# A change to a kernel

A Trainium2 kernel in raw Bass. Each change is traced through the code before it is run; then its result is given, and at the end why.

## The inputs

From the reference program:

~~~python
D_MODEL = 2048
BATCH = 1
SEQ = 256
DEPTH = 2
N_MEM = 256
EPS = 1e-6
SC_WIDTH = 1024
SC_KERNEL = 3
SSD_HEADS = 32
SSD_HEAD_DIM = 64
SSD_WIDTH = SSD_HEADS * SSD_HEAD_DIM
SSD_STATE = 128
SSD_GROUPS = 4
SSD_CONV = 4
SSD_CHUNK = 128
SSD_CONV_DIM = SSD_WIDTH + 2 * SSD_GROUPS * SSD_STATE
DT_MIN = 0.001
DT_MAX = 0.1
MLA_HEADS = 16
MLA_Q_RANK = 768
MLA_KV_RANK = 512
MLA_NOPE = 128
MLA_ROPE = 64
MLA_V = 128
MLA_WIDTH = MLA_HEADS * MLA_V
ROPE_THETA = 10000.0
Q_BLOCK = 128
MEM_HEADS = 4
MEM_HEAD_DIM = 128
MEM_WIDTH = MEM_HEADS * MEM_HEAD_DIM
EVEN_SPLITS = (SC_WIDTH, SC_WIDTH, SC_WIDTH, SC_WIDTH,
               SSD_WIDTH, SSD_CONV_DIM, SSD_HEADS, MEM_WIDTH, MEM_WIDTH)
EVEN_IN = sum(EVEN_SPLITS)
EVEN_OUT = SC_WIDTH + SSD_WIDTH + MEM_WIDTH
ODD_SPLITS = (MLA_Q_RANK, MLA_KV_RANK, MLA_ROPE, MLA_WIDTH, MEM_WIDTH, MEM_WIDTH)
ODD_IN = sum(ODD_SPLITS)
ODD_OUT = MLA_WIDTH + MEM_WIDTH
DEPTH_2 = 1
CHUNK = 64
N_MIXERS = 4
D_FF = 4 * D_MODEL
LRU_C = 8.0
def setup_inputs(seed=0):
    out = dict(first_inputs(seed))
    for name, value in second_inputs(seed + 1).items():
        if name != "x":
            out[name + "_2"] = value
    return out
def setup_inputs(seed=0):
    import zlib
    import numpy as np
    out = dict(_drawn_inputs(seed))
    spreads = {}
    factors = {'mem_norm_w': 8.0,
     'ssd_conv_b': 4.463,
     'norm1_w': 4.374,
     'mla_q_norm_w': 8.0,
     'mla_kv_norm_w': 6.811,
     'norm2_2': 3.304,
     'final_norm_2': 2.883,
     'ret_gn_gain_2': 5.112}
    for name, (base, spread) in spreads.items():
        noise = np.random.default_rng([zlib.crc32(name.encode()), seed]).standard_normal(out[name].shape)
        drawn = base * np.exp(spread * noise) if base else spread * noise
        out[name] = __import__('jax').numpy.asarray(drawn.astype(out[name].dtype))
    for name, factor in factors.items():
        out[name] = (out[name] * factor).astype(out[name].dtype)
    return out
~~~

## The kernel

This version passes the check below. Parts that the changes do not touch are left out, as marked.

~~~python
from contextlib import ExitStack
import numpy as np
import concourse.bass as bass
from concourse import mybir
P = 128
T = 256
D = 2048
EPS = 1e-6
AHEAD = 2
HALF = 8
F32 = mybir.dt.float32
F32R = mybir.dt.float32r
# ... lines 13 to 66 left out
class Count:
    def __init__(self, first, per=0, i=0):
        self.first, self.per, self.i = first, per, i
    def __call__(self, j, lead=0):
        return self.i * self.per + (self.first + j + lead)
    def slot(self, j, n):
        assert self.per % n == 0
        return (self.first + j) % n
    def half(self, j, h, lead=0):
        return self.i * (2 * self.per) + (2 * (self.first + j) + h + 1 + lead)
    def filled(self, j):
        assert self.per % 4 == 0
        return self.i * (self.per * 4) + 16 * ((self.first + j) // 4 + 1)
def build(nc, streams, w_dt, vecs, consts, mla_mask, ret_tab, ret_decay, pos, x, mem, out):
    ctx = ExitStack()
    with ctx:
        def sb(name, shape, dt=F32):
            return ctx.enter_context(nc.sbuf_tensor(name, shape, dt))
        def sem(name):
            return ctx.enter_context(nc.semaphore(name))
        NB = 2
        raw = sb("raw", [P, 4, 16, 128])
        w_hi = sb("w_hi", [P, 4, 8, 128], F32R)
        w_lo = sb("w_lo", [P, 4, 8, 128], F32R)
        hs = sb("hs", [P, 16, 2, T], F32R)
# ... lines 92 to 94 left out
        kv = sb("kv", [P, 2048])
        half = sb("half", [P, NB, T])
# ... lines 97 to 100 left out
        GEN = 4610
        gen = sb("gen", [P, GEN])
        pj = ctx.enter_context(nc.psum_tensor("pj", [P, 2, 512], F32))
        mx = ctx.enter_context(nc.psum_tensor("mx", [P, 6, 512], F32))
        cum_rows = nc.dram_tensor("cum_rows", [64, P], F32).ap()
        kv_spill = nc.dram_tensor("kv_spill", [2, P, 2048], F32).ap()
        x_spill = nc.dram_tensor("x_spill", [P, 16 * T], F32).ap()
        gain_spill = nc.dram_tensor("gain_spill", [1, D], F32).ap()
        ident, ones, upto, after = (con[:, CONST[n][0]:CONST[n][1]] for n in ("ident", "ones", "upto", "after"))
        keys = kv[:, 0:1024].rearrange("p (n t) -> p n t", n=4)
        values = kv[:, 1024:2048].rearrange("p (m c) -> p m c", m=2)
        xflat = xT[:].rearrange("p a b -> p (a b)")
# ... lines 113 to 115 left out
        def carve(start, sizes):
            views, at = [], start
            for n in sizes:
                if at < GEN and at + n > GEN:
                    at = GEN
                views.append(gen[:, at:at + n] if at + n <= GEN else xflat[:, at - GEN:at - GEN + n])
                at += n
            assert at <= GEN + 16 * T, at
            return views
# ... lines 125 to 160 left out
        split_ready = sem("weights_split_ready")
        half_started = sem("half_started")
        output_ready = sem("output_ready")
        half_copied = sem("half_copied")
        evacuated = sem("evacuated")
# ... lines 166 to 181 left out
        S = {n: sem(n) for n in names}
# ... lines 183 to 194 left out
        NORM = {"ssd": 0, "b_latent": 4, "q": 5, "kv": 6, "b_final": 7, "b_ret": 8, "ret_a": 9, "ret_b": 13, "b_mlp": 17}
# ... lines 196 to 227 left out
        em2, em3, sz_, em0, em1, xdt0, xdt1 = carve(GEN, [512, 512, 1024, 512, 512, 512, 512])
# ... lines 229 to 235 left out
        ssq = xflat[:, 3072:4096].rearrange("p (a t) -> p a t", a=4)
        cosT, sinT, krA, krB, latr = carve(0, [256, 256, 256, 256, 2560])
        lraw = latr.rearrange("p (a t) -> p a t", a=10)
        lnv, lny, lnt, lrstd = carve(3584, [256] * 4)
        mq_m, mz_m, mt_m, qsq_, p_m, pt_m = carve(GEN, [512, 512, 512, 512, 1024, 1024])
# ... lines 241 to 249 stand in the diff
        o_r = kv[:, 0:1024].rearrange("p (a t) -> p a t", a=4)
        vrow_r = kv[:, 1024:2048].rearrange("p (k c) -> p k c", k=2)
# ... lines 252 to 254 left out
        up_t = [kv[:, 256 * k:256 * k + 256] for k in range(4)]
        up_v, up_y, up_n, rstd_sq = (kv[:, 256 * k:256 * k + 256] for k in range(4, 8))
        gain_row, fin_junk = xflat[:, 0:2048], [xflat[:, 2048:2560], xflat[:, 2560:3072]]
        fin_sum, fin = small[:, 0:8], small[:, 16:24]
        @block.sync
        def _(sp):
            def load(name, i, j, reused=True):
# ... lines 262 to 264 left out
                if reused:
                    sp.wait_ge(split_ready, c.half(j - 4, 1))
# ... lines 267 to 302 left out
        def _(pool):
            pool.nop().then_inc(S["kv_free"], 1)
            def spill(i):
                pool.wait_ge(evacuated, outputs("mem", i)(5, 1 + NB))
                pool.wait_ge(S["keys_ready"], i * 1 + 1)
                pool.dma_start(kv_spill[i], kv[:]).then_inc(S["kv_spilled"], 16)
# ... lines 309 to 316 left out
            pool.dma_start(x_spill[:, 0:2048], xflat[:, 0:2048]).then_inc(S["x_spilled"], 16)
# ... lines 318 to 320 left out
            pool.dma_start(x_spill[:, 2048:], xflat[:, 2048:]).then_inc(S["x_spilled"], 16)
# ... lines 322 to 344 left out
            pool.dma_start(xflat[:, 0:2048], x_spill[:, 0:2048]).then_inc(S["x_loaded"], 16)
            pool.wait_ge(S["x_loaded"], 16)
            pool.wait_ge(S["y_ssd"], 16)
            pool.dma_start(xflat[:, 2048:], x_spill[:, 2048:]).then_inc(S["x_loaded"], 16)
            pool.wait_ge(S["y_mem"], 4)
            pool.dma_start(kv[:], kv_spill[0]).then_inc(S["kv_loaded"], 16)
            pool.dma_start(pos_i, pos).then_inc(S["pos_loaded"], 16)
            pool.wait_ge(S["h_ready"], 16)
            pool.dma_start(x_spill, xflat).then_inc(S["x_spilled"], 16)
            pool.wait_ge(S["x_spilled"], 48)
            pool.wait_ge(S["mem_scores"], 8)
            pool.dma_start(mask, mla_mask).then_inc(S["mask_loaded"], 16)
            def mla_body(i):
                pool.wait_ge(evacuated, outputs("mla", i)(2, 1 + NB))
                for h in range(4):
                    a, b = 32 * h, 32 * (h ^ 1)
                    ins = nc.gpsimd.tensor_tensor(qro[a:a + 32], qr[b:b + 32], sinT[b:b + 32], ALU.mult)
# ... lines 362 to 372 stand in the diff
            with pool.Fori(1, last) as h:
                pool.wait_ge(S["decay_used"], h * 1)
# ... lines 375 to 383 left out
        def _(act):
            A = nc.scalar.activation
            def split(name, i, j, h):
                it = part(name, i, j, h)
                if it:
                    c, p, s, a, b = it
                    act.wait_ge(loaded[c.slot(p, 4)], c.filled(p))
                    if h == 0 or (name in ("out0", "out1") and j % 2 == 0) or (name, j) == ("mla", 6) or (by_rows(name, j) and j != 7):
                        act.wait_ge(half_started, c.half(p - 2, h, 1))
                    w, hi, lo = weights(name, i, j + AHEAD, c, p, s, h, a, b)
                    A(hi, w, ACT.Copy).then_inc(hi_ready, 1)
            def copy_half(name, i, o, weight=1):
                c = outputs(name, i)
                act.wait_ge(output_ready, c(o, 1))
                A(half[:, c.slot(o, NB)], pj[:, c.slot(o, NB), 0:T], ACT.Copy).then_inc(half_copied, weight)
            def rows_out(name, i, r, dst, scale=1.0, sums=None):
                O = outputs(name, i)
                act.wait_ge(output_ready, O(4 + r, 1))
                A(dst, pj[:, O.slot(4 + r, NB)], ACT.Copy, scale=scale, accum_out=sums).then_inc(half_copied, 1)
# ... lines 403 to 420 left out
            def hi_columns(g, dst, w):
                act.wait_ge(S["transposed"], g + 1)
                for u in range(2):
                    c = 2 * g + u
                    A(dst[:, c, 0], mx[:, g % 6, T * u:T * (u + 1)], ACT.Copy, scale=V(w, c)).then_inc(S["part_hi"], 1)
            def first_split(s):
                if s % 2 == 0:
                    act.wait_ge(loaded[s // 2], 16)
                A(w_hi[:, s], raw[:, s // 2, HALF * (s % 2):HALF * (s % 2) + HALF], ACT.Copy).then_inc(hi_ready, 1)
# ... lines 430 to 435 left out
            def mem_body(i):
                for j in range(8):
# ... lines 438 to 457 left out
                    for c in H0.get((i, j), ()):
                        act.wait_ge(S["x_normed"], c + 1)
                        A(hs[:, c, 0], x_norm[:, c], ACT.Copy).then_inc(S["x_hi"], 1)
                    if i == 1 and j == 0:
                        act.dma_start(wdt[:], w_dt).then_inc(S["wdt_loaded"], 16)
                    if i == 1 and j == 4:
                        act.wait_ge(S["wdt_loaded"], 16)
                        A(wd[:, :, 0:32], wdt[:], ACT.Copy).then_inc(S["dt_split"], 1)
# ... lines 466 to 477 left out
            A(dtl[0:64], mx[0:64, 1], ACT.Copy).then_inc(S["dt_copied"], 1)
            def gate_out_body(i):
                for j in range(4):
                    if i == 1 and j == 2:
                        act.wait_ge(S["dte_logits"], 1)
                        A(cum_out, mx[0:64, 2, 0:128], ACT.Copy).then_inc(S["cum_ready"], 1)
# ... lines 484 to 526 left out
            def ssd_body(i):
                O = outputs("ssd", i)
                M = Count(0, 1, i)
                for j in range(12):
                    if j == 6:
                        act.wait_ge(S["cb_ready"], i * 1 + 1)
                        A(brow, mx[:, 0, 256:384], ACT.Copy).then_inc(S["brow_ready"], 1)
                        act.wait_ge(S["mem_pt"], M(0, 1))
                        A(pt_s, mx[:, 4], ACT.Copy).then_inc(S["mem_pt_copied"], 1)
# ... lines 536 to 559 left out
                    if j == 10:
                        act.wait_ge(S["state_ready"], i * 1 + 1)
                        A(state, mx[:, 5], ACT.Copy).then_inc(S["state_copied"], 1)
# ... lines 563 to 579 left out
                for n in range(4):
                    act.wait_ge(S["ssd_y"], i * 4 + n + 1)
                    A(ys[:, i * 4 + 4 + n, 0], xs[:, n], ACT.Copy).then_inc(S["y_ssd_hi"], 1)
# ... lines 583 to 585 left out
            def lat_squares(k, dst, c, n):
                act.wait_ge(S["latent_ready"], k)
                A(dst, lraw[:, c:c + n], ACT.Square).then_inc(S["latent_squares"], 1)
            def lat_high(k, c, n):
                act.wait_ge(S["lat_scaled"], k)
                for t in range(c, c + n):
                    A(lat[:, t, 0], lraw[:, t], ACT.Copy, scale=V("kv_norm", t)).then_inc(S["lat_hi"], 1)
            def latent_q():
                for j in range(6):
# ... lines 595 to 600 left out
                    if j == 0:
                        rsqrt(NORM["b_latent"] + 1, nv, ny)
# ... lines 603 to 609 left out
            def latent_kv():
                for j in range(5):
                    if j == 4:
                        lat_squares(4, kvsq, 0, 4)
                    split("latent_kv", 0, j, 0)
                    if j == 1:
# ... lines 616 to 634 stand in the diff
                            for q in range(2):
                                A(p_m[:, 512 * u + T * q:512 * u + T * q + T], mx[:, u, T * q:T * q + T], ACT.Exp,
# ... lines 637 to 643 stand in the diff
                    copy_half(name, 0, j)
                    split(name, 0, j, 1)
                    if i == 0 and j == 2:
                        rsqrt(NORM["q"] + 1, lnv, lny)
                    if i == 1 and j == 0:
                        rsqrt(NORM["kv"] + 1, lnv, lny)
# ... lines 650 to 652 left out
                A(mt_m, mz_m, ACT.Tanh, scale=0.5).then_inc(S["mz_tanh"], 1)
            latent_q()
            act.wait_ge(S["kv_loaded"], 16)
            memq_body(0)
            latent_kv()
            memq_body(1)
# ... lines 659 to 665 stand in the diff
                        for u in range(2):
                            for q, a, b in ((0, 0, 128), (1, 128, 384)):
                                k = 2 * u + q
                                e = s_[:, 384 * u + a:384 * u + b]
# ... lines 670 to 679 left out
                    if j == 4:
                        act.wait_ge(output_ready, O(5, 1))
                        A(vrow_, pj[:, O.slot(5, NB)], ACT.Copy).then_inc(half_copied, 1)
# ... lines 683 to 685 left out
                    if j == 7:
                        act.wait_ge(S["mla_pt"], i * 1 + 1)
                        A(pt_.rearrange("p (u c) -> p u c", u=2), mx[:, 3:5, 0:384],
                          ACT.Copy).then_inc(S["mla_pt_copied"], 1)
# ... lines 690 to 696 left out
            def ret_body(name, first):
                def body(i, opening=False):
                    O = outputs(name, i)
                    for j in range(12):
                        if j == 9:
# ... lines 702 to 704 left out
                            A(kv[:, 0:1024], o_psum, ACT.Copy).then_inc(S["ret_o"], 1)
# ... lines 706 to 713 left out
                        if j == 11:
                            act.wait_ge(S["ret_gated"], i * 1 + (first + 1))
                            A(ys[:, bass.ds(i * 4, 3)][:, :, 0], o_r[:, 0:3], ACT.Copy).then_inc(S["ret_hi"], 1)
# ... lines 717 to 734 left out
            for b in range(FF_BLOCKS):
                def up_body(i, opening=False):
                    for j in range(4):
# ... lines 738 to 742 left out
                        if b == 0 and j in (1, 2):
                            act.wait_ge(S["rows_turned"], i * 2 + j)
                            A(fin_part(i, j - 1), mx[:, 1 + j], ACT.Copy).then_inc(S["rows_copied"], 1)
# ... lines 746 to 772 left out
                def fin_scale(r, n):
                    w = rows[:, r, 512 * n:512 * n + 512]
                    A(w, w, ACT.Copy, scale=fin[:, 2 + r:3 + r]).then_inc(S["fin_act"], 1)
# ... lines 776 to 780 left out
        def _(dve):
            v = nc.vector
            TT, TS, STT = v.tensor_tensor, v.tensor_scalar, v.scalar_tensor_tensor
            def split(name, i, j, h):
                it = part(name, i, j, h)
                if it:
                    c, p, s, a, b = it
                    dve.wait_ge(hi_ready, c.half(p, h))
                    w, hi, lo = weights(name, i, j + AHEAD, c, p, s, h, a, b)
                    TT(lo, w, hi.bitcast(F32), ALU.subtract).then_inc(split_ready, 1)
            def evac(name, i, o, dst, weight=1, scale=None, via=None):
# ... lines 792 to 794 left out
                if scale is None:
                    TT(dst, pj[:, k, T:2 * T], half[:, k], ALU.add).then_inc(evacuated, weight)
                else:
# ... lines 798 to 800 left out
                    TT(dst, via, scale, ALU.mult).then_inc(evacuated, weight)
# ... lines 802 to 835 left out
            def lo_columns(g, dst, w):
                for u in range(2):
                    c = 2 * g + u
                    dve.wait_ge(S["part_hi"], 2 * g + 2)
                    STT(out=dst[:, c, 1], in0=mx[:, g % 6, T * u:T * u + T], scalar=V(w, c),
                        in1=dst[:, c, 0].bitcast(F32), op0=ALU.mult, op1=ALU.subtract).then_inc(S["part_taken"], 1)
            def first_split(s):
                dve.wait_ge(hi_ready, s + 1)
                TT(w_lo[:, s], raw[:, s // 2, HALF * (s % 2):HALF * (s % 2) + HALF], w_hi[:, s].bitcast(F32),
                   ALU.subtract).then_inc(split_ready, 1)
# ... lines 846 to 1025 left out
            def softmax_shift(M, heads, scores):
                for u in range(heads):
                    dve.wait_ge(S["mem_scores"], M(u, 1))
                    v.reduce_max(mstat[:, 4 * u:4 * u + 2], scores(u).rearrange("p (q k) -> p q k", q=2), AX.X)
                    dve.drain()
                    TS(mstat[:, 4 * u:4 * u + 2], mstat[:, 4 * u:4 * u + 2], -MEM_SCALE, None,
                       ALU.mult).then_inc(S["mem_shift"], 1)
            def softmax_scale(M, heads, probs):
                for u in range(heads):
                    dve.wait_ge(S["mem_probs"], M(u, 1))
                    v.reciprocal(mstat[:, 4 * u + 2:4 * u + 4], mstat[:, 4 * u + 2:4 * u + 4])
                    dve.drain()
                    for q in range(2):
                        ins = TS(probs[u][:, T * q:T * q + T], probs[u][:, T * q:T * q + T],
                                 mstat[:, 4 * u + 2 + q:4 * u + 3 + q], None, ALU.mult)
                    ins.then_inc(S["mem_scaled_probs"], 1)
# ... lines 1042 to 1044 left out
            def ssd_body(i):
                w0 = VEC["ssd_conv"][0]
                M = Count(0, 1, i)
# ... lines 1048 to 1060 left out
                def silu(n):
                    dve.wait_ge(S["conv_tanh"], i * 6 + (n + 1))
                    dst = (bT, cT, xs[:, 0], xs[:, 1], xs[:, 2], xs[:, 3])[n]
# ... lines 1064 to 1077 left out
                for j in range(12):
# ... lines 1079 to 1091 left out
                    if j == 8:
                        dve.wait_ge(S["mem_pv"], M(0, 1))
# ... lines 1094 to 1160 left out
            dve.wait_ge(S["x_loaded"], 16)
# ... lines 1162 to 1190 left out
            def latent_q():
                for j in range(6):
                    split("latent_q", 0, j, 0)
                    if j == 0:
                        inverse_rms(NORM["b_latent"] + 1, 0, D, nv, ny, nt, rstd[:, 0:T])
                    evac("latent_q", 0, j, lraw[:, 4 + j], scale=rstd[:, 0:T], via=(krA, krB)[j % 2])
                    if j % 2:
                        dve.drain().then_inc(S["latent_ready"], 1)
                    split("latent_q", 0, j, 1)
                    angles(j)
# ... lines 1201 to 1211 stand in the diff
                dve.drain()
                v.tensor_copy(krB[64:128], krA[64:128])
                v.memset(krB[0:64], 0.0)
                dve.drain()
# ... lines 1216 to 1224 stand in the diff
                        dve.drain()
                        TT(kvsq[:, 0], kvsq[:, 0], kvsq[:, 1], ALU.add)
                        dve.drain().then_inc(S["latent_sums"], 1)
                    evac("latent_kv", 0, j, lraw[:, j] if j < 4 else krA, scale=rstd[:, 0:T])
# ... lines 1229 to 1236 stand in the diff
            def lat_low(k, c, n):
                for t in range(n):
                    dve.wait_ge(S["lat_hi"], k + t + 1)
                    STT(out=lat[:, c + t, 1], in0=lraw[:, c + t], scalar=V("kv_norm", c + t),
                        in1=lat[:, c + t, 0].bitcast(F32), op0=ALU.mult, op1=ALU.subtract).then_inc(S["lat_ready"], 1)
            def lat_root(k):
                dve.wait_ge(S["rsqrt_ready"], k)
                newton(lnv, lny, lnt, lrstd)
            def mem_gate(i):
                M = Count(4, 2, i)
                dve.wait_ge(S["mz_tanh"], i * 1 + 5)
# ... lines 1248 to 1254 stand in the diff
                      ).then_inc(S["y_mem"], 2)
            def memq_body(i):
# ... lines 1257 to 1264 stand in the diff
                    if i == 0 and j == 0:
                        dve.wait_ge(S["latent_squares"], 3)
                        TT(qsq[0], qsq[0], qsq[1], ALU.add)
                        dve.drain()
                        TT(qsq[0][:, 0], qsq[0][:, 0], qsq[0][:, 1], ALU.add)
# ... lines 1270 to 1290 stand in the diff
            memq_body(1)
            dve.wait_ge(S["mask_loaded"], 16)
            s3 = s_.rearrange("p (u c) -> p u c", u=2)
            def mla_gate(i):
                dve.wait_ge(S["mla_tanh"], i * 1)
                STT(out=zz_, in0=zt_, scalar=1.0, in1=zz_, op0=ALU.add, op1=ALU.mult)
                dve.drain()
                dve.wait_ge(S["mla_pv"], i * 1)
                STT(out=zt_, in0=mx[:, 5], scalar=0.5, in1=zz_, op0=ALU.mult, op1=ALU.mult)
                yy = ys[:, bass.ds(i * 2 + 2, 2)]
                hi_lo((yy[:, :, 0], yy[:, :, 1]), zt_.rearrange("p (u t) -> p u t", u=2)).then_inc(S["y_mla"], 1)
            def mla_body(i, opening=False):
                for j in range(8):
                    if j == 5:
                        if not opening:
                            mla_gate(i)
                        dve.wait_ge(S["mla_scores"], i * 1 + 1)
                        TT(s3, mx[:, 0:2, 0:384], mask.unsqueeze(1).to_broadcast([P, 2, 384]), ALU.add)
                        dve.drain()
                        pm = pstat[:, 0:4].rearrange("p (u q) -> p u q", u=2)
                        v.reduce_max(pm[:, :, 0], s3[:, :, 0:128], AX.X)
# ... lines 1312 to 1319 stand in the diff
                        dve.drain()
                        for u in range(2):
                            for q, a, b in ((0, 0, 128), (1, 128, 384)):
                                k = 8 + 2 * u + q
                                e = s_[:, 384 * u + a:384 * u + b]
                                ins = TS(e, e, pstat[:, k:k + 1], None, ALU.mult)
                        ins.then_inc(S["mla_probs_scaled"], 1)
# ... lines 1327 to 1332 stand in the diff
                        TT(qr, qr, cosT, ALU.mult)
                        dve.drain()
                        TT(qr, qr, qro, ALU.add)
                        dve.drain().then_inc(S["qk_ready"], 1)
                    elif j < 3:
                        evac("mla", i, j, (qn[0], qn[1], qr)[j])
                        if opening and j == 1:
                            lat_low(8, 2, 2)
# ... lines 1341 to 1347 left out
            dve.wait_ge(S["x_loaded"], 48)
            residual("out1", 2, x_all=64)
            def ret_variance():
                dve.wait_ge(S["stat_ready"], NORM["b_ret"] + 1)
# ... lines 1352 to 1357 left out
            def ret_inverse():
                dve.wait_ge(S["rsqrt_ready"], NORM["b_ret"] + 1)
# ... lines 1360 to 1461 left out
            for b in range(FF_BLOCKS):
                def up_body(i, opening=False):
                    for j in range(4):
# ... lines 1465 to 1469 left out
                        if opening and j == 0:
                            dve.wait_ge(S["rsqrt_ready"], NORM["b_mlp"] + 1)
# ... lines 1472 to 1480 left out
                def down_body(i):
                    name = f"down{b}"
                    O = outputs(name, i)
                    def add(r):
                        dve.wait_ge(output_ready, O(r, 1))
                        w = rows[:, r, bass.ds(i * 512, 512)]
                        TT(w, w, pj[:, O.slot(r, NB)], ALU.add).then_inc(evacuated, 1)
# ... lines 1488 to 1540 left out
        def _(pe):
            mm = nc.tensor.matmul
            def panel(name, i, j, pieces, before={}, mid={}, late=()):
# ... lines 1544 to 1547 left out
                half_ = cut(j, sizes[j])
                pe.wait_ge(split_ready, c.half(j, 0))
                for o, moving, at, opens, closes, weight in pieces:
                    k = O.slot(o, NB)
# ... lines 1552 to 1572 stand in the diff
                        ins.then_inc(output_ready, weight)
            def row_panel(name, i, j, src, out_, opens, closes, last=False):
                c, O = panels(name, i), outputs(name, i)
                s = 2 * c.slot(j, 2)
                if opens or last:
                    order = [(r, u) for r in range(2) for u in range(4)]
                else:
                    order = [(r, u) for h in range(2) for r in range(2) for u in (2 * h, 2 * h + 1)]
                pe.wait_ge(split_ready, c.half(j, 0))
                for n, (r, u) in enumerate(order):
                    if n == (2 if opens or last else 4):
                        pe.wait_ge(split_ready, c.half(j, 1))
                    if opens and u == 0:
# ... lines 1586 to 1590 left out
                    if n in (0, 6 if opens or last else 4):
                        ins.then_inc(half_started, 1)
# ... lines 1593 to 1598 left out
            def whole(name, i, j, src, before={}, mid={}, o=None):
                panel(name, i, j, [(j if o is None else o, tiles(src, 0, 16), 0, True, True, 1)], before, mid)
# ... lines 1601 to 1627 left out
            def first_panel():
# ... lines 1629 to 1633 left out
                for g in range(8):
                    if g % 4 == 0:
                        pe.wait_ge(split_ready, c.half(0, g // 4))
                    pe.wait_ge(S["part_taken"], 2 * g + 2)
                    for t in range(2 * g, 2 * g + 2):
                        h, u = t // 8, t % 8
                        ins = mm(pj[:, k], w_hi[:, s + h, u], ys[:, t], start=t == 0, stop=False)
                        if u == 0:
                            ins.then_inc(half_started, 1)
# ... lines 1643 to 1699 left out
            def residual(name, ppo, src, before, done=0, late=()):
                def body(i, begin=0, last_tiles=()):
                    for j in range(begin, len(SHAPES[name][0])):
                        n = SHAPES[name][0][j]
                        a = (j % ppo) * n
                        panel(name, i, j, [(j // ppo, tiles(src, a, a + n), 0, j % ppo == 0, j % ppo == ppo - 1, 1)],
                              {t - a: w for t, w in before.items() if a <= t < a + n},
                              late=last_tiles if j == 0 else ())
# ... lines 1708 to 1710 left out
            def two_panels(name, src, cut_, wait):
                c, O = panels(name, 0), outputs(name, 0)
                def some(j, a, b):
                    s, k = 2 * c.slot(j, 2), O.slot(j, NB)
                    for t in range(a, b):
                        h, u = t // HALF, t % HALF
                        if u == 0:
                            pe.wait_ge(split_ready, c.half(j, h))
                        ins = mm(pj[:, k], w_hi[:, s + h, u], src[:, t], start=t == 0, stop=False)
                        if j == 0 and u == 0:
                            ins.then_inc(half_started, 1)
                        if j == 1 and t == cut_:
                            ins.then_inc(half_started, 2)
# ... lines 1724 to 1746 left out
            def mem_pt(probs, bank):
                for k in range(2):
                    for q in range(2):
                        ins = transpose_to(mx[:, bank, T * k + 128 * q:T * k + 128 * q + 128],
                                           probs[:, T * q + 128 * k:T * q + 128 * k + 128])
                ins.then_inc(S["mem_pt"], 1)
# ... lines 1753 to 1757 left out
            def ssd_body(i):
                O = outputs("ssd", i)
                M = Count(0, 1, i)
# ... lines 1761 to 1768 left out
                def scores():
# ... lines 1770 to 1786 left out
                def turned():
                    pe.wait_ge(S["mem_scaled_probs"], M(0, 1))
                    mem_pt(probs_s, 4)
                def values_():
                    pe.wait_ge(S["mem_pt_copied"], M(0, 1))
                    mem_pv(vh_s, pt_s, 3)
                inside = {2: {4: scores}, 5: {6: cb, 10: turned}, 7: {2: values_}, 10: {9: yoff}, 11: {15: stat}}
# ... lines 1794 to 1810 left out
            residual("out0", 2, ys, {3: (S["y_mem"], 4)} | {16 + n: (S["y_ssd"], 13 + n) for n in range(4)}, late=(3,))
# ... lines 1812 to 1815 left out
                return sum_
            def turn_probs(i):
# ... lines 1818 to 1831 stand in the diff
                def scores():
                    pe.wait_ge(evacuated, outputs(f"memq{i}")(1, 1 + NB))
# ... lines 1834 to 1840 stand in the diff
                whole("latent_q", 0, j, hs)
            pe.wait_ge(S["kv_loaded"], 16)
            memq_body(0, {1: {8: lat_sum(2, qsq[0][:, 0])}})
            for j in range(5):
                whole("latent_kv", 0, j, hs, mid={4: lambda: turn_probs(0)} if j == 1 else
                      {4: lambda: mem_values(0)} if j == 2 else {})
            memq_body(1, {0: {4: lat_sum(3, kvsq[:, 0])}})
            def mla_values(i):
                pe.wait_ge(S["mla_pt_copied"], i * 1)
                for u in range(2):
                    mm(mx[:, 5, T * u:T * u + T], vrow_[:, 128 * u:128 * u + 128], pt_[:, 384 * u:384 * u + 256],
                       start=True, stop=False)
                    ins = mm(mx[:, 5, T * u + 128:T * u + 256], vrow_[:, T + 128 * u:T + 128 * u + 128],
                             pt_[:, 384 * u + 256:384 * u + 384], start=False, stop=True)
                ins.then_inc(S["mla_pv"], 1)
            def mla_body(i, opening=False):
                O = outputs("mla", i)
                kv_t, q_t, h_t = tiles(lat, 0, 4), tiles(lat, 4, 10), tiles(hs, 0, 16)
                def scores():
                    pe.wait_ge(S["qk_ready"], i * 1 + 1)
                    for u, kr_ in enumerate((krA, krB)):
                        for q, a, n in ((0, 0, 128), (1, 128, 256)):
                            dst = mx[:, u, a:a + n]
# ... lines 1864 to 1866 left out
                def turned():
# ... lines 1868 to 1872 left out
                def values_panel():
                    c = panels("mla", i)
                    s, bank = 2 * c.slot(4, 2), pj[:, O.slot(5, NB)]
                    pe.wait_ge(split_ready, c.half(4, 1))
                    pe.wait_ge(evacuated, O(5, 1))
                    for r in range(2):
                        for t in range(4):
                            dst = bank[:, T * r:T * r + T]
                            x_hi, x_lo = (lat[:, t, q, 128 * r:128 * r + 128] for q in range(2))
                            ins = mm(dst, x_hi, w_hi[:, s:s + 2, t], start=t == 0, stop=False)
                            if r == t == 0:
                                ins.then_inc(half_started, 1)
                            mm(dst, x_hi, w_lo[:, s:s + 2, t], start=False, stop=False)
                            ins = mm(dst, x_lo, w_hi[:, s:s + 2, t], start=False, stop=t == 3)
# ... lines 1887 to 1893 stand in the diff
                    if opening and j == 3:
                        pe.wait_ge(S["lat_ready"], 10)
# ... lines 1896 to 1898 left out
                    if opening and j == 5:
                        pe.wait_ge(S["krope_ready"], 1)
                    panel("mla", i, j, (
                        [(0, q_t, 0, True, True, 1)], [(1, q_t, 0, True, True, 1)], [(2, q_t, 0, True, True, 1)],
                        [(3, kv_t, 0, True, True, 1), (4, kv_t, 4, True, True, 1)], None, [(6, h_t, 0, True, True, 1)],
                        [(7, h_t[0:8], 0, True, False, 1)], [(7, h_t[8:16], 0, False, True, 1)])[j],
                          mid=inside.get(j, {}))
# ... lines 1906 to 1911 left out
            def ret_body(name, first):
                def body(i, opening=False):
# ... lines 1914 to 1916 left out
                    def pv():
                        pe.wait_ge(S["ret_vcent"], i * 1 + (first + 1))
                        pe.wait_ge(S["decay_used"], i * 1 + (first + 1))
                        for n in range(4):
                            dst = mx[:, 3 + n // 2, T * (n % 2):T * (n % 2) + T]
# ... lines 1922 to 1950 left out
            def up_panel(name, i, j):
                c, O = panels(name, i), outputs(name, i)
                s, k = 2 * c.slot(j, 2), O.slot(j, NB)
                pe.wait_ge(split_ready, c.half(j, 0))
                pe.wait_ge(evacuated, O(j, 1))
                order = [4 * t + 2 * h + u for h in range(2) for t in range(4) for u in range(2)]
                for n, t in enumerate(order):
                    h, u = n // 8, n % 8
                    if n == 8:
                        pe.wait_ge(split_ready, c.half(j, 1))
                    ins = mm(pj[:, k], w_hi[:, s + h, u], hs[:, t], start=n == 0, stop=False)
                    if u == 0:
                        ins.then_inc(half_started, 1)
# ... lines 1964 to 2080 left out
def _constants():
# ... lines 2082 to 2086 left out
    mask = np.concatenate([causal, np.zeros((P, 128), np.float32), causal], axis=1)
    half_ = np.arange(0, 256, 2, dtype=np.float32)
# ... lines 2089 to 2099 left out
def kernel(**inputs):
# ... lines 2101 to 2103 left out
    con, mask, tab, decay = _constants()
# ... lines 2105 to 2118 left out
~~~

## The check

Each version is built for the chip and then run in the instruction-level simulator with its race detector on. The run must end, and the outputs must be finite and agree with the reference within bounds. A version can fail by a data race, a semaphore race, a deadlock, NaN or inf, wrong values, a read of memory that it has not written, or a refusal by the build. The simulator fills memory that was never written with NaN and refuses most reads of bytes that still belong to an earlier tile. The race detector takes semaphore waits and drains, with what follows from them, as order. Queue order serves between TensorE's matmuls and transposes, except in the row-tile case below; on another engine it does not order a compute instruction's write after an earlier compute instruction's read, whatever the distance. It also counts as data races, when nothing orders them, two engines on one PSUM bank and 32-partition quadrant, reads included; two matmuls from different row tiles of one tiling mode into one bank and quadrant; and two Pool instructions in which different Q7 cores both read or both write the same 16 partitions, the cores being counted from each operand's start partition. A wait on an engine's compute instruction covers its earlier compute instructions. Most reads of SBUF or PSUM bytes last written under another tensor's name are refused, padding included.

## Change 1, to the kernel above

~~~diff
--- before.py
+++ after.py
@@ -241,9 +241,9 @@
         kvsq = xflat[:, 0:1024].rearrange("p (a t) -> p a t", a=4)
         qsq = [w.rearrange("p (a t) -> p a t", a=2) for w in (qsq_, gen[:, 3584:4096])]
         qn_, kn_, vt_, vrow_, zz_, zt_, qr, qro = carve(1024, [512] * 6 + [256] + [256])
-        s_, pt_ = carve(GEN + 2432, [768, 768])
-        mask = kv[:, 0:384]
+        s_, pt_, mask = kv[:, 0:768], xflat[:, 3200:3968], xflat[:, 1536:1920]
         qn, kn, vtm = ([w[:, 0:256], w[:, 256:512]] for w in (qn_, kn_, vt_))
+        turned_in = (2, 3), (2, 5)
         ang, kk_, tt_ = lnv, lny, lnt
         pos_i = lrstd.bitcast(I32)
         rq, t12, q_r, k_r, vt_r, sd, dec, cs_r, th_r = carve(0, [512, 512, 512, 512, 512, 384, 384, 512, 512])
@@ -362,11 +362,11 @@
                 ins.then_inc(S["rope_turned"], 1)
             mla_body(0)
             pool.wait_ge(S["y_mem"], 8)
-            pool.dma_start(xflat[:, 0:2048], x_spill[:, 0:2048]).then_inc(S["x_loaded"], 16)
+            pool.dma_start(xflat[:, 0:1536], x_spill[:, 0:1536]).then_inc(S["x_loaded"], 16)
             run(pool, "mla", mla_body, 1)
             pool.wait_ge(S["x_loaded"], 48)
             pool.wait_ge(S["y_mla"], 8)
-            pool.dma_start(xflat[:, 2048:], x_spill[:, 2048:]).then_inc(S["x_loaded"], 16)
+            pool.dma_start(xflat[:, 1536:], x_spill[:, 1536:]).then_inc(S["x_loaded"], 16)
             pool.dma_start(cs_r, ret_tab).then_inc(S["ret_tab_loaded"], 16)
             pool.dma_start(dec, ret_decay[0]).then_inc(S["decay_loaded"], 16)
             last = RET_HEADS
@@ -616,19 +616,21 @@
                         mem_turned(0)
                     copy_half("latent_kv", 0, j)
                     split("latent_kv", 0, j, 1)
-                    if j == 0:
+                    if j == 1:
                         lat_high(1, 4, 2)
                         lat_high(2, 6, 2)
+                    if j == 2:
                         lat_high(3, 8, 2)
             def mem_turned(i):
                 M = Count(4, 2, i)
                 for u in range(2):
                     act.wait_ge(S["mem_pt"], M(u, 1))
-                    A(pt_m[:, 512 * u:512 * u + 512], mx[:, 2 + u], ACT.Copy).then_inc(S["mem_pt_copied"], 1)
+                    A(pt_m[:, 512 * u:512 * u + 512], mx[:, turned_in[i][u]], ACT.Copy).then_inc(S["mem_pt_copied"], 1)
             def memq_body(i):
                 name = f"memq{i}"
                 M = Count(4, 2, i)
                 for j in range(4):
+                    split(name, 0, j, 0)
                     if j == 3:
                         for u in range(2):
                             act.wait_ge(S["mem_shift"], M(u, 1))
@@ -637,7 +639,6 @@
                                   scale=MEM_SCALE, bias=mstat[:, 4 * u + q:4 * u + q + 1],
                                   accum_out=mstat[:, 4 * u + 2 + q:4 * u + 3 + q])
                             act.drain().then_inc(S["mem_probs"], 1)
-                    split(name, 0, j, 0)
                     if i == 0 and j == 0:
                         act.wait_ge(S["latent_sums"], 1)
                         lat_squares(3, qsq[1], 8, 2)
@@ -659,7 +660,7 @@
             def mla_body(i, opening=False):
                 O = outputs("mla", i)
                 for j in range(8):
-                    if opening and j == 3:
+                    if opening and j == 6:
                         mem_turned(1)
                     if j == 6:
                         act.wait_ge(S["mla_shift"], i * 1 + 1)
@@ -1201,11 +1202,12 @@
                     if j == 4:
                         dve.wait_ge(S["latent_squares"], 2)
                         TT(qsq[0], qsq[0], qsq[1], ALU.add).then_inc(S["latent_sums"], 1)
-            def rotated_keys():
+            def turned_keys():
                 for h in range(4):
                     a, b = 32 * h, 32 * (h ^ 1)
                     TT(krB[a:a + 32], krA[b:b + 32], sinT[b:b + 32], ALU.mult)
                 dve.drain()
+            def rotated_keys():
                 TT(krA, krA, cosT, ALU.mult)
                 dve.drain()
                 TT(krA, krA, krB, ALU.add)
@@ -1216,9 +1218,13 @@
                 v.memset(krA[64:128], 0.0).then_inc(S["krope_ready"], 1)
             def latent_kv():
                 for j in range(5):
+                    split("latent_kv", 0, j, 0)
+                    if j == 0:
+                        softmax_scale(Count(4, 2, 0), 2, [p_m[:, 0:512], p_m[:, 512:1024]])
+                    if j == 1:
+                        lat_scale(8, 2)
                     if j == 3:
                         mem_gate(0)
-                    split("latent_kv", 0, j, 0)
                     if j == 4:
                         dve.wait_ge(S["latent_squares"], 4)
                         TT(kvsq[:, 0:2], kvsq[:, 0:2], kvsq[:, 2:4], ALU.add)
@@ -1229,8 +1235,11 @@
                     if j == 3:
                         dve.drain().then_inc(S["latent_ready"], 1)
                     split("latent_kv", 0, j, 1)
-                    if j < 3:
-                        lat_low(2 * j, 4 + 2 * j, 2)
+                    if j == 0:
+                        lat_scale(4, 2)
+                        lat_scale(6, 2)
+                    if j >= 2:
+                        lat_low(2 * (j - 2), 2 * j, 2)
             def lat_scale(c, n):
                 TT(lraw[:, c:c + n], lraw[:, c:c + n], lrstd.unsqueeze(1).to_broadcast([P, n, T]),
                    ALU.mult).then_inc(S["lat_scaled"], 1)
@@ -1248,7 +1257,8 @@
                 STT(out=mz_m, in0=mt_m, scalar=1.0, in1=mz_m, op0=ALU.add, op1=ALU.mult)
                 dve.drain()
                 dve.wait_ge(S["mem_pv"], M(1, 1))
-                STT(out=mt_m.rearrange("p (u t) -> p u t", u=2), in0=mx[:, 4:6, 0:256], scalar=0.5,
+                pv = mx[:, 2].rearrange("p (u t) -> p u t", u=2) if i else mx[:, 4:6, 0:256]
+                STT(out=mt_m.rearrange("p (u t) -> p u t", u=2), in0=pv, scalar=0.5,
                     in1=mz_m.rearrange("p (u t) -> p u t", u=2), op0=ALU.mult, op1=ALU.mult)
                 yy = ys[:, bass.ds(i * 2, 2)]
                 hi_lo((yy[:, :, 0], yy[:, :, 1]), mt_m.rearrange("p (u t) -> p u t", u=2)
@@ -1257,8 +1267,6 @@
                 name = f"memq{i}"
                 M = Count(4, 2, i)
                 for j in range(4):
-                    if j == 3:
-                        softmax_shift(M, 2, lambda u: mx[:, u])
                     split(name, 0, j, 0)
                     if i == 1 and j == 0:
                         variance(NORM["kv"] + 1, 4, 512, lnv)
@@ -1270,21 +1278,23 @@
                         dve.drain().then_inc(S["latent_sums"], 1)
                     if i == 0 and j == 2:
                         variance(NORM["q"] + 1, 4, 768, lnv)
-                    if j == 3:
-                        softmax_scale(M, 2, [p_m[:, 0:512], p_m[:, 512:1024]])
+                    if j == 2:
+                        softmax_shift(M, 2, lambda u: mx[:, u])
+                    if i == 0 and j == 3:
+                        lat_root(NORM["q"] + 1)
+                    if i == 1 and j == 1:
+                        lat_root(NORM["kv"] + 1)
+                    if i == 1 and j == 3:
+                        rotated_keys()
                     evac(name, 0, j, (mq_m, mz_m)[j // 2][:, T * (j % 2):T * (j % 2) + T], scale=rstd[:, 0:T])
                     split(name, 0, j, 1)
-                    if i == 0 and j == 2:
-                        lat_root(NORM["q"] + 1)
-                        for c in (4, 6, 8):
-                            lat_scale(c, 2)
                     if i == 1 and j == 0:
-                        rotated_keys()
+                        turned_keys()
                     if i == 1 and j == 1:
-                        lat_root(NORM["kv"] + 1)
                         lat_scale(0, 4)
-                    if i == 1 and j == 2:
+                    if i == 1 and j == 3:
                         lat_low(6, 0, 2)
+                        dve.drain()
             latent_q()
             memq_body(0)
             latent_kv()
@@ -1312,8 +1322,6 @@
                         v.reduce_max(pm[:, :, 1], s3[:, :, 128:384], AX.X)
                         dve.drain()
                         TS(pstat[:, 0:4], pstat[:, 0:4], -MLA_SCALE, None, ALU.mult).then_inc(S["mla_shift"], 1)
-                        if opening:
-                            mem_gate(1)
                     if j == 6:
                         dve.wait_ge(S["mla_probs"], i * 1 + 1)
                         v.reciprocal(pstat[:, 8:12], pstat[:, 4:8])
@@ -1327,6 +1335,10 @@
                     if j == 3:
                         evac("mla", i, 3, kn[0])
                     split("mla", i, j, 0)
+                    if opening and j == 4:
+                        softmax_scale(Count(4, 2, 1), 2, [p_m[:, 0:512], p_m[:, 512:1024]])
+                    if opening and j == 7:
+                        mem_gate(1)
                     if j == 3:
                         evac("mla", i, 4, kn[1])
                         dve.wait_ge(S["rope_turned"], i * 1 + 1)
@@ -1552,21 +1564,28 @@
                     if opens:
                         pe.wait_ge(evacuated, O(o, 1))
                     order = [t for t in range(len(moving)) if t not in late] + list(late)
-                    for t in order:
-                        m = moving[t]
-                        h = int(at + t >= half_)
-                        u = at + t - h * half_
-                        if h and u == 0:
-                            pe.wait_ge(split_ready, c.half(j, 1))
-                        if at + t in mid:
-                            mid[at + t]()
-                        if at + t in before:
-                            pe.wait_ge(*before[at + t])
-                        ins = mm(pj[:, k], w_hi[:, s + h, u], m, start=opens and t == 0, stop=False)
-                        if u == 0 and not (h and late):
-                            ins.then_inc(half_started, 1 if h else started)
-                        ins = mm(pj[:, k, 0:T], w_lo[:, s + h, u], m[:, 0], start=False,
-                                 stop=closes and t == order[-1])
+                    for h in (0, 1):
+                        mine = [t for t in order if int(at + t >= half_) == h and not (h == 0 and t in late)]
+                        if h:
+                            mine += list(late)
+                        for n in range(0, len(mine), 2):
+                            for t in mine[n:n + 2]:
+                                g = int(at + t >= half_)
+                                u = at + t - g * half_
+                                if g and u == 0:
+                                    pe.wait_ge(split_ready, c.half(j, 1))
+                                if at + t in mid:
+                                    mid[at + t]()
+                                if at + t in before:
+                                    pe.wait_ge(*before[at + t])
+                                ins = mm(pj[:, k], w_hi[:, s + g, u], moving[t], start=opens and t == 0, stop=False)
+                                if u == 0 and not (g and late):
+                                    ins.then_inc(half_started, 1 if g else started)
+                            for t in mine[n:n + 2]:
+                                g = int(at + t >= half_)
+                                u = at + t - g * half_
+                                ins = mm(pj[:, k, 0:T], w_lo[:, s + g, u], moving[t][:, 0], start=False,
+                                         stop=closes and t == order[-1])
                     if late:
                         ins.then_inc(half_started, 1)
                     if closes:
@@ -1818,14 +1837,15 @@
                 M = Count(4, 2, i)
                 for u in range(2):
                     pe.wait_ge(S["mem_scaled_probs"], M(u, 1))
-                    mem_pt(p_m[:, 512 * u:512 * u + 512], 2 + u)
+                    mem_pt(p_m[:, 512 * u:512 * u + 512], turned_in[i][u])
             def mem_values(i):
                 M = Count(4, 2, i)
                 for u in range(2):
-                    pe.wait_ge(S["mem_pt_copied"], M(u, 1))
+                    pe.wait_ge(S["mem_pt_copied"], M(1 if i else u, 1))
+                    dst = mx[:, 2, T * u:T * u + T] if i else mx[:, 4 + u, 0:T]
                     for m in range(2):
                         a = 256 * i + 128 * u
-                        ins = mm(mx[:, 4 + u, 0:T], values[:, m, a:a + 128],
+                        ins = mm(dst, values[:, m, a:a + 128],
                                  pt_m[:, 512 * u + T * m:512 * u + T * m + T], start=m == 0, stop=m == 1)
                     ins.then_inc(S["mem_pv"], 1)
             def memq_body(i, inside):
@@ -1834,7 +1854,7 @@
                     for u in range(2):
                         mem_scores(mq_m[:, T * u:T * u + T], keys[:, i * 2 + u], u)
                 for j in range(4):
-                    whole(f"memq{i}", 0, j, hs, mid={12: scores} if j == 2 else inside.get(j, {}))
+                    whole(f"memq{i}", 0, j, hs, mid={6: scores} if j == 2 else inside.get(j, {}))
             pe.wait_ge(S["h_ready"], 15)
             whole("latent_q", 0, 0, hs, {15: (S["h_ready"], 16)}, {14: lambda: square_sum(1)})
             for j in range(1, 6):
@@ -1887,7 +1907,7 @@
                     ins.then_inc(output_ready, 1)
                 inside = {5: {2: scores}, 7: {4: turned}}
                 if opening:
-                    inside |= {2: {3: lambda: turn_probs(1)}, 5: {0: lambda: mem_values(1), 2: scores}}
+                    inside = {5: {2: scores, 8: lambda: turn_probs(1)}, 7: {0: lambda: mem_values(1), 4: turned}}
                 else:
                     inside |= {0: {4: lambda: mla_values(i)}}
                 for j in range(8):
~~~

### Trace

1. Hunks in order.
 - Views: `s_` to kv[0:768], `mask` to xflat[1536:1920]; `pt_` stays at xflat 3200:3968; new `turned_in`.
 - Pool: the x reload is split at 1536 instead of 2048.
 - ACT: `lat_high` moves to latent_kv j=1 and 2; `mem_turned` banks come from `turned_in`; the memq `split` goes before Exp; `mem_turned(1)` moves to mla j=6.
 - DVE: `turned_keys` is separated; `softmax_scale`, `lat_scale`, `lat_low`, `lat_root` and `mem_gate` move; pv for i=1 reads bank 2.
 - PE: `panel` pairs tiles (two hi, then two lo); memq scores go to tile 6; `turn_probs(1)` to mla j5 tile 8; `mem_values(1)` to j7 tile 0, into bank 2.

2. Layout. `carve(GEN, ...)` starts at xflat 0: mq_m 0:512, mz_m 512:1024, mt_m 1024:1536, qsq_ 1536:2048, p_m 2048:3072, pt_m 3072:4096. The mask therefore lies on qsq_. Does its DMA hit a live qsq? The Pool waits `mem_scores` 8. Count(4,2,1) makes the memq1 scores 7 and 8, so PE's `lat_sum(2, qsq[0][:, 0])` in memq0 precedes it on TensorE, and qsq's ACT and DVE writers precede that. The x spill out of xflat is awaited by `x_spilled` 48. DVE waits `mask_loaded` 16 before reading. Closed.

3. `s_` on kv[0:768] covers keys. The last key read is the memq1 scores; DVE writes `s3` after `mla_scores`, a later PE event. `values` starts at column 1024, so `mem_values(1)` at j7 does not meet `s_`. The later `A(kv[:, 0:1024], o_psum, ...)` follows PE work after the last `s_` read.

4. `pt_` overlaps pt_m. ACT writes `pt_` after `mla_pt` 1, incremented in `turned` (j7 tile 4), and `mem_values(1)` reads pt_m at j7 tile 0, earlier on TensorE. The new place of `s_` also takes it off p_m, which is now live until j5.

5. Reload. The first part, xflat[0:1536], covers mq, mz and mt; it waits `y_mem` 8, which the last `mem_gate(1)` gives. The rest, including mask and `pt_`, waits `y_mla` 8, after every mask read and after PE's `mla_pv`. Does out1 read columns 6 and 7 on count 48 alone? `dve.wait_ge(S["x_loaded"], 48)` then `residual("out1", 2, x_all=64)`: the spot where x_all is awaited is left out. Six columns are covered at 48; the printed lines do not decide more.

6. PSUM, i=1. Transposes go to banks 2 and 5; ACT copies both at j6. `mem_values(1)` waits `M(1, 1)` = 4+2+1+1 = 8, so both copies are finished before bank 2 is written again. Its group u=0 closes before u=1 starts; clearing bits leaves the finished data. DVE reads bank 2 after `mem_pv` 8. mla uses 0 and 1 for scores, 3 and 4 for turned, 5 for pv; `mla_values(1)` waits `mla_pt_copied`, after ACT's bank 5 copy. The shape `mx[:, 2].rearrange(... u=2)` is 2×256, with one PSUM tensor input in the STT: legal.

7. Banks 0 and 1: `turn_probs(1)` used to precede the mla scores and order ACT's Exp before them. Now scores (j5 tile 2) come first, and `qk_ready` is raised at DVE j3, before `softmax_scale(1)` at j4. Is Exp still ordered? Panel j5 waits `split_ready`, given by DVE's mla split at j=3, which waits `hi_ready` from ACT's mla split, after the memq1 Exp on ACT. A wait on that instruction covers the earlier Exp. Closed.

8. Waiting in memq. PE j2 tile 6 needs output 1 evacuated; DVE does that in j1. DVE j2 `split` needs ACT's, which needs the second half of panel 2 started (tile 8), after tile 6. Then the shift, then ACT j3 Exp. `lat_root(q)` at j3 waits an rsqrt made at ACT's end of j2; `lat_root(kv)` at j1 one made at j0. No cycle.

9. latent_kv. DVE j0 split needs panel 0's second half, then scales the probabilities; PE j1 tile 4 transposes; ACT j1 split needs panel 1's tile 8, then `mem_turned(0)`; PE j2 tile 4 makes the values; DVE j3 gates. `lat_scaled` counts 1 and 2 at j0, 3 at j1, 4 in memq1; ACT asks 1 and 2 at j1, 3 at j2. `lat_low` for j=2,3,4 gives (0,4),(2,6),(4,8), waiting `lat_hi` up to 6, available after ACT j2. kvsq over mq and mz is written after `latent_ready` 4, which follows the gate.

10. mla opening. DVE j4 scales; PE j5 tile 8 turns; ACT j6 copies, then waits `mla_shift` from DVE j5, which waits only the scores at tile 2; PE j7 tile 0 makes values; tile 4 waits DVE's j6 work; DVE j7 split needs panel 7's second half, then gates. No PE step through j7 needs DVE j7. No cycle.

11. Same-engine order. `turned_keys` ends in a drain, so `TT(krA, krA, cosT)` is ordered after its reads. lat_low(6,0,2), moved late, reads lraw 0 and 1, which are gen 1024:1536, the bytes of `qn`; the added `dve.drain()` orders the mla evac writes after it. `lrstd` is read by `lat_scale(8, 2)` at latent_kv j1 and rewritten in memq1 j1, with drains between (kvsq sums at j4). The krB products take in0 and in1 from the same quadrant b.

12. `panel`. With 16 tiles and half 8, h=0 runs hi0, hi1, lo0, lo1, ..., lo7; h=1 starts with hi8, which raises `half_started` after every half-0 read. The start flag is on hi0 over the whole bank, so lo accumulates where bits are set. Late tile 3 is removed from h=0 and appended once to h=1; g is recomputed, and the final increment follows. `order[-1]` remains last. A late tile in the second half would be issued twice, but the printed `late=(3,)` lies in the first half, and out1's call is not printed. An h with no tiles just skips.

13. Weighing. Nothing printed fails. The riskiest new access is mla scores overwriting banks 0 and 1 before `softmax_scale(1)`; `dve.wait_ge(hi_ready, c.half(p, h))` closes it. The open point is the 1536 split against the hidden x_all wait. The forecast is a pass, with a race on x columns 6 and 7 the main alternative.

Verdict before the run: it passes the check (chance of passing: 76 in 100).

### Result

The version passed the check. It also gave the right result on a Trainium2 chip.

## Why change 1 passed

A near version failed with a data race:

~~~text
RaceCondition: Single-core race (core 0)
WRITE(gen) without proper synchronization with prior op READ(gen) which is DVE instruction #1071, but this WRITE is only synchronized with DVE instructions through #1069.
[cut]
~~~

From that version to this one:

~~~diff
--- before.py
+++ after.py
@@ -1295,4 +1295,5 @@
                     if i == 1 and j == 3:
                         lat_low(6, 0, 2)
+                        dve.drain()
             latent_q()
             memq_body(0)
~~~

The edit moves `lat_low(6, 0, 2)` from memq1's j=2 to its j=3, the end of that body. It reads `lraw` columns 0 and 1. `latr` starts at gen 1024, so these are gen 1024:1280 and 1280:1536, the bytes of `qn[0]` and `qn[1]`, which `evac("mla", i, j, (qn[0], qn[1], qr)[j])` writes at mla j=0 and j=1.

In the earlier kernel the drains inside `softmax_shift` and `softmax_scale` at j=3 came after those reads. The reads now come at the end of j=3, and the printed lines show no other drain between them and the mla writes. The added `dve.drain()` closes the gap.

The near version lacks only that drain. Its message names a write to `gen` against a read by DVE #1071, synchronized only through #1069: by the views, an evacuation into `qn[0]` or `qn[1]` against an STT of `lat_low(6, 0, 2)`; the message does not say which of the two. The rule that decides is the checker's stated one: off TensorE, queue order does not order a compute instruction's write after an earlier compute instruction's read; a drain or a wait does.

The trace in hindsight. The forecast was right. Step 11 decided it: it places the reads at gen 1024:1536, the bytes of `qn`, and closes them with "the added `dve.drain()` orders the mla evac writes after it". The near version's run confirms that this line is needed.

Step 13 names banks 0 and 1 as the riskiest access; the wait chain of step 7 holds, while the run points to step 11's place. Step 5's doubt, the 1536 split against the unseen use of `x_all=64`, rested on left-out lines; the pass settles it for the checker, and the chip gave the right result.

To carry over. When a VectorE read is moved later, list the drains that used to stand between it and the next VectorE write to the same bytes under another view, and check that one drain or wait still does.
